# A change to a kernel

A Trainium2 kernel in Tile. Each change is traced through the code before it is run; then its result is given, and at the end why.

## The inputs

From the reference program:

~~~python
D_MODEL = 1024
BATCH = 1
SEQ = 256
DEPTH = 2
HEAD_DIM = 64
A_HEADS = 8
A_KV = 2
B_HEADS = 8
B_KV = 2
C_HEADS = 16
D_FF = 2816
GRID_W = 64
Q_BLOCK = 128
WINDOW = 128
NA_KH = 8
NA_KW = 16
ROPE_THETA = 10000.0
EPS = 1e-6
EVEN_IN = (A_HEADS + 2 * A_KV + B_HEADS + 2 * B_KV) * HEAD_DIM
EVEN_OUT = (A_HEADS + B_HEADS) * HEAD_DIM
ODD_IN = 3 * C_HEADS * HEAD_DIM
ODD_OUT = C_HEADS * HEAD_DIM
NEG_INF = -1e30
kernel_name = "hybrid_axial_window_neighbourhood_encoder"
_drawn_inputs = setup_inputs
def setup_inputs(seed: int = 0) -> dict:
    key = jax.random.key(seed)
    ks = iter(jax.random.split(key, 32))
    f32 = jnp.float32
    n_even = (DEPTH + 1) // 2
    n_odd = DEPTH // 2
    def w(shape, fan_in):
        return jax.random.normal(next(ks), shape, f32) * (fan_in ** -0.5)
    def gain(shape):
        return 1.0 + 0.1 * jax.random.normal(next(ks), shape, f32)
    return {
        "x": jax.random.normal(next(ks), (BATCH, SEQ, D_MODEL), f32),
        "ffn1_norm": gain((DEPTH, D_MODEL)),
        "ffn1_w_gate": w((DEPTH, D_MODEL, D_FF), D_MODEL),
        "ffn1_w_up": w((DEPTH, D_MODEL, D_FF), D_MODEL),
        "ffn1_w_down": w((DEPTH, D_FF, D_MODEL), D_FF),
        "mix_norm": gain((DEPTH, D_MODEL)),
        "ffn2_norm": gain((DEPTH, D_MODEL)),
        "ffn2_w_gate": w((DEPTH, D_MODEL, D_FF), D_MODEL),
        "ffn2_w_up": w((DEPTH, D_MODEL, D_FF), D_MODEL),
        "ffn2_w_down": w((DEPTH, D_FF, D_MODEL), D_FF),
        "even_w_in": w((n_even, D_MODEL, EVEN_IN), D_MODEL),
        "a_q_norm": gain((n_even, HEAD_DIM)),
        "a_k_norm": gain((n_even, HEAD_DIM)),
        "b_sink": 0.5 * jax.random.normal(next(ks), (n_even, B_HEADS), f32),
        "even_w_out": w((n_even, EVEN_OUT, D_MODEL), EVEN_OUT),
        "odd_w_qkv": w((n_odd, D_MODEL, ODD_IN), D_MODEL),
        "c_rel_bias": 0.1 * jax.random.normal(next(ks), (n_odd, C_HEADS, 2 * NA_KH - 1, 2 * NA_KW - 1), f32),
        "odd_w_out": w((n_odd, ODD_OUT, D_MODEL), ODD_OUT),
        "final_norm": gain((D_MODEL,)),
    }
def setup_inputs(seed=0):
    import zlib
    import numpy as np
    out = dict(_drawn_inputs(seed))
    spreads = {}
    factors = {'a_q_norm': 7.02, 'a_k_norm': 7.752, 'b_sink': 42.889, 'c_rel_bias': 3.317}
    for name, (base, spread) in spreads.items():
        noise = np.random.default_rng([zlib.crc32(name.encode()), seed]).standard_normal(out[name].shape)
        drawn = base * np.exp(spread * noise) if base else spread * noise
        out[name] = __import__('jax').numpy.asarray(drawn.astype(out[name].dtype))
    for name, factor in factors.items():
        out[name] = (out[name] * factor).astype(out[name].dtype)
    return out
~~~

## The kernel

This version passes the check below. Parts that the changes do not touch are left out, as marked.

~~~python
from contextlib import ExitStack
from functools import partial
import numpy as np
import concourse.bass as bass
import concourse.tile as tile
from concourse import mybir
F32 = mybir.dt.float32
F32R = mybir.dt.float32r
BF16 = mybir.dt.bfloat16
AF = mybir.ActivationFunctionType
ALU = mybir.AluOpType
AX = mybir.AxisListType
PSUM = bass.MemoryType.PSUM
P = 128
T = 256
NT = 2
D = 1024
KD = D // P
FF = 2816
HD = 64
GRID_W = 64
ROWS = T // GRID_W
EPS = 1e-6
THETA = 10000.0
NEG = -1e30
SCALE = HD ** -0.5
FF_CHUNKS = [512, 512, 512, 512, 384, 384]
DOWN = {
    0: "p0 p1 p2 s3 p4 s5 p6 s7 p8 p10 p9",
    2: "p0 p2 p1 p3 s5 p4 s7 p10 s8 p6 p9",
    3: "p0 p2 s5 s3 p10 s8 p4 p1 s6 p9 p7",
    5: "p3 p0 s2 s5 p4 s1 p9 s7 s8 p6 p10",
}
FIT = {"wp": 7, "sum": 3}
RAWS = 3
RATE = {0: 0.6, 2: 0.68, 3: 0.51, 5: 0.68}
DOWN_RATE = {0: 1.24, 2: 1.38, 3: 1.32, 5: 1.2}
ENDS = {0: [0.43, 0], 2: [0.4, 1], 3: [0.34, 3], 5: [0.26, 2]}
EVEN_RATE = [0.38, 0.48, 0.48, 0.48, 0.5]
ODD_RATE = [0.51, 0.41, 0.51, 0.49, 0.51, 0.39, 0.49, 0.51]
HELD = 2
X_WAIT = 5
R_WAIT = 3
GLU_WAIT = 14
NAT_WAIT = 2
ROPE_WAIT = [3, 3]
KB_WAIT = {
    "a": [8, 7],
    "b": [8, 9],
}
KA_WAITS = [[1, 6], [0, 5]]
QA_WAIT = [9, 9]
ROWS, ROWS_WAIT = 4, 30
BIAS_WAIT, BIAS_GAP = 4, [0, 3]
EVEN_GAP = {
    "a": [2, 2, 2, 2, 2, 2, 2, 2],
    "b": [2, 2, 2, 3, 2, 2, 3, 2],
}
ODD_GAP = [[7, 4, 4, 4, 4, 4, 4, 4], [3, 3, 5, 3, 3, 3, 5, 4]]
EVEN_WAITS = {
    "a": [[2, 3, 4, 0], [0, 3, 3, 1, 1, 1], [2, 3, 4, 0], [0, 3, 3, 1, 1, 0], [2, 3, 2, 0], [0, 3, 3, 1, 0, 0], [3, 4, 3, 0], [1, 3, 3, 1, 3, 0]],
    "b": [[1, 3, 3, 0], [0, 3, 2, 0, 0, 2], [1, 3, 2, 1], [0, 3, 0, 0, 3, 2], [2, 3, 2, 2], [0, 3, 2, 0, 0, 1], [0, 3, 2, 0], [0, 2, 2, 0, 0, 1]],
}
ODD_WAITS = [
    [[2, 4, 5, 4], [4, 5, 5, 3, 1, 2], [2, 4, 5, 4], [2, 5, 5, 5, 1, 2], [2, 4, 5, 4], [2, 6, 3, 3, 1, 2], [2, 4, 7, 4], [2, 4, 6, 3, 0, 2]],
    [[0, 2, 4, 4], [4, 3, 3, 5, 0, 3], [0, 4, 4, 4], [4, 3, 3, 6, 0, 2], [0, 4, 4, 6], [4, 2, 3, 5, 0, 2], [0, 4, 4, 4], [4, 2, 1, 5, 0, 0]],
]
SEVEN = {
    0: {2: 3},
    2: {1: 3, 3: 2},
    3: {1: 2, 3: 2},
    5: {2: 3},
}
AHEAD_RATE = {
# ... lines 75 to 79 left out
SEVEN_RATE = {
# ... lines 81 to 85 left out
SEVEN_WAIT = {
# ... lines 87 to 91 left out
SEVEN_GAP = {
# ... lines 93 to 97 left out
WARM = 6
FILL = [1, 2]
SQ_WAIT = [4, 8]
AHEAD_START = 8
FIRST = [1, 1, 2, 2, 2]
FILLER = 112
HALF = [slice(0, HD), slice(HD, P)]
ROW = 224
BANKS = {"pj": 2, "s": 3, "o": 1, "tp": 2}
ORDERED = {
    mybir.EngineType.PE, mybir.EngineType.Activation, mybir.EngineType.DVE, mybir.EngineType.SP, mybir.EngineType.Pool
}
class Split:
    def __init__(self, raw, uses, first=False, narrow=False, kind="wp", then=None):
        self.raw, self.first, self.narrow, self.kind, self.then = raw, first, narrow, kind, then
        n = raw.shape[1]
        self.left = sum(uses[i % len(uses)] for i in range(n))
        self.parts, self.made = None, 0
    def step(self):
        return 1 if self.narrow else self.raw.shape[1]
class Piece:
    def __init__(self, split, i):
        self.split, self.i, self.w = split, i, split.raw.shape[-1]
def constants():
    f = np.float32
    def angles(pos, dim):
        inv = f(THETA) ** (-np.arange(0, dim, 2, dtype=f) / f(dim))
        a = pos.astype(f)[:, None] * inv[None, :]
        return np.cos(a), np.sin(a)
# ... lines 127 to 153 left out
def pairs(stage):
    return [({"p": "plain", "s": "strassen"}[o[0]], int(o[1:])) for o in DOWN[stage].split()]
class Stage:
    def __init__(self, n):
        self.n, self.hT, self.r = n, [[], []], [None, None]
class Trunk:
    def __init__(self, ctx, tc, a, out):
        self.ctx, self.tc, self.nc, self.a, self.out = ctx, tc, tc.nc, a, out
        pool = lambda name, bufs, **kw: ctx.enter_context(tc.tile_pool(name=name, bufs=bufs, **kw))
        self.one = pool("one", 1)
        self.ph = None
        self.raw = pool("raw", RAWS)
# ... lines 166 to 169 left out
        self.rate = RATE[0]
        self.tasks, self.last, self.last_v = [], [], [[], []]
        self.units, self.whole, self.queue, self.due, self.half = self.plan(), [], [], 0, None
        self.live = {kind: 0 for kind in FIT}
        self.hts = {}
    def name(self, s):
        self.n += 1
        return f"{s}_{self.n}"
    def bank(self, tag):
        return self.acc.tile([P, 512], F32, tag=tag, name=self.name(tag), bufs=BANKS[tag])
    def t(self, shape, tag, bufs=1, dtype=F32):
        return self.ph.tile(shape, dtype, tag=tag, name=self.name(tag), bufs=bufs)
    def little(self, shape, tag, bufs=1):
        return self.two.tile(shape, F32, tag=tag, name=self.name(tag), bufs=bufs)
    def phase(self, body, *args):
        with self.tc.tile_pool(name=self.name("phase"), bufs=1, reuse_waits="tile") as self.ph:
            body(*args)
    def spawn(self, gen, wait=0):
        task = [wait, gen]
        self.tasks.append(task)
        return task
    def start(self, gen):
        task = self.spawn(gen)
        self.step(task)
        return task
    def step(self, task):
        try:
            task[0] = next(task[1])
        except StopIteration:
            self.tasks.remove(task)
            task[1] = None
    def finish(self, task):
        while task[1] is not None:
            self.tick(False)
    def tick(self, supply=True):
        self.low()
        for task in list(self.tasks):
            task[0] -= 1
            if task[0] <= 0 and task[1] is not None:
                self.step(task)
        if supply:
            self.due += self.rate
            n = self.whole[0].step() if self.whole else 1
            if self.due >= n and self.room():
                self.due = min(self.due - n, n)
                self.supply()
    def room(self):
        if not self.whole:
            return False
        split = self.whole[0]
        return split.made > 0 or self.live[split.kind] < FIT[split.kind]
    def plan(self):
        a = self.a
        def columns(w2d, spans, units=None, kind="narrow"):
            w = sum(n for _, n in spans)
            k = 0
            for nk in units or (4, 4):
                pieces, o = [], 0
                for c0, n in spans:
                    src = w2d[k * P : (k + nk) * P, c0 : c0 + n].rearrange("(k p) n -> p k n", p=P)
                    pieces.append(((slice(0, P), slice(0, nk), slice(o, o + n)), src))
                    o += n
                yield pieces, nk, w, [2], kind
                k += nk
        def ffn(n, l, stage):
            c0 = 0
            for ci, w in enumerate(FF_CHUNKS):
                first = stage == 0 and c0 == 0
                if ci in SEVEN[stage]:
                    for k in range(0, KD, 2):
                        pieces = []
                        for i, name in enumerate(("_w_gate", "_w_up")):
                            src = a[n + name][l][k * P : (k + 2) * P, c0 : c0 + w].rearrange("(k p) n -> p k n", p=P)
                            pieces.append(((slice(0, P), slice(0, 2), slice(i * w, i * w + w)), src))
                        yield pieces, 2, D, [2], "strassen" if k >= KD - 2 * SEVEN[stage][ci] else "wide"
                    c0 += w
                    continue
                yield from columns(a[n + "_w_gate"][l], [(c0, w)], FIRST if first else None, "narrow" if first else "wide")
                yield from columns(a[n + "_w_up"][l], [(c0, w)], None, "wide")
                c0 += w
            for i, (kind, pair) in enumerate(pairs(stage)):
                src = a[n + "_w_down"][l][2 * pair * P : 2 * (pair + 1) * P, :].rearrange("(k p) n -> p k n", p=P)
                uses = [2, 3 if stage == 5 and i >= len(pairs(stage)) - HELD else 2]
                yield [(slice(0, P), src)], 2, D, uses, "wide" if kind == "plain" else kind
        def even():
            w_in, w_out = a["even_w_in"][0], a["even_w_out"][0]
            for spans in ([(512, 256), (1280, 256)], [(768, 512)], [(0, 512)]):
                yield from columns(w_in, spans)
            for g in (1, 0):
                for nh in range(2):
                    pieces = []
                    for s in range(2):
                        r0 = g * 512 + s * 256
                        src = w_out[r0 : r0 + 256, nh * 512 : nh * 512 + 512].rearrange("(j p) n -> p j n", p=HD)
                        pieces.append((slice(64 * s, 64 * s + 64), src))
                    yield pieces, 4, 512, [2], "narrow"
        def odd():
            w_qkv, w_out = a["odd_w_qkv"][0], a["odd_w_out"][0]
            for g in range(2):
                for i in (1, 0, 2):
                    yield from columns(w_qkv, [(i * D + g * 512, 512)])
            for g in range(2):
                for nh in range(2):
                    src = w_out[g * 512 : g * 512 + 512, nh * 512 : nh * 512 + 512].rearrange("(j p) n -> p j n", p=P)
                    yield [(slice(0, P), src)], 4, 512, [2], "narrow"
        yield from ffn("ffn1", 0, 0)
        yield from even()
        yield from ffn("ffn2", 0, 2)
        yield from ffn("ffn1", 1, 3)
        yield from odd()
        yield from ffn("ffn2", 1, 5)
    def load(self):
        unit = next(self.units, None)
        if unit is None:
            return
        pieces, nk, w, uses, kind = unit
        if nk * w > 512:
            raw = self.raw.tile([P, nk, w], F32, tag="raw", name=self.name("raw"))
        else:
            raw = self.t([P, nk, w], "raw", 2)
        for sl, src in pieces:
            self.nc.sync.dma_start(raw[sl], src)
        halves = lambda t: t.rearrange("p (a w) -> p a w", a=2)
        if kind == "strassen":
            self.coming(self.strassen(raw, halves))
        else:
            views = [halves(raw[:, k, :]) for k in range(nk)] if w == D else [raw[:, k : min(k + 2, nk), :] for k in range(0, nk, 2)]
            self.coming([Split(view, uses, n == 0, kind == "narrow") for n, view in enumerate(views)])
    def coming(self, splits):
        self.whole += splits
        self.queue += [Piece(split, i) for split in splits for i in range(split.raw.shape[1])]
    def strassen(self, raw, halves):
# ... lines 302 to 305 left out
        def all_sums():
            two = splits[2].raw = self.t([P, 2, 512], "two")
            add(two, second[:, 1:2, :].to_broadcast([P, 2, 512]), halves(flat[:, 512:1536]))
            add(b12, two[:, 1, :], b22)
            add(b11, b12, b21)
        splits = [
            Split(second[:, 0:1, :], [1], True, then=all_sums),
            Split(first, [1]),
            Split(first, [1], kind="sum"),
# ... lines 315 to 317 left out
    def supply(self):
# ... lines 319 to 323 left out
        if split.parts is None:
            if split.first:
                self.load()
            if split.kind == "wp":
                split.parts = [self.wp.tile([P, 2, 512], F32R, tag=n, name=self.name(n)) for n in ("hi", "lo")]
# ... lines 329 to 331 left out
            self.live[split.kind] += 1
        sl = slice(split.made, split.made + split.step())
        self.high_part(split.parts[0][:, sl], split.raw[:, sl])
        split.made = sl.stop
# ... lines 336 to 338 left out
    def low(self):
        if self.half is None:
            return
        split, sl = self.half
        self.half = None
        hi, lo = split.parts
        self.low_part(lo[:, sl], split.raw[:, sl], hi[:, sl])
        if split.then is not None:
            split.then()
            split.then = None
    def take(self, n):
        while len(self.queue) < n:
            self.load()
        got, self.queue = self.queue[:n], self.queue[n:]
        return got
    def mm(self, ps, lh, piece, first, last, sl=slice(None), on=False):
        split = piece.split
        while split.made <= piece.i:
# ... lines 357 to 366 left out
        self.tick()
    def high_part(self, hi, src):
        self.nc.scalar.activation(hi, src, AF.Copy)
    def low_part(self, lo, src, hi):
        self.nc.vector.tensor_tensor(lo, src, hi.bitcast(F32), op=ALU.subtract)
    def rstd(self, ss, n, width):
        nc = self.nc
        v = self.two.tile([P, 16], F32, tag="var", name=self.name("var"))
        nc.vector.tensor_scalar(v[:, :n], ss, 1.0 / width, EPS, op0=ALU.mult, op1=ALU.add)
        r = self.two.tile([P, 16], F32, tag=f"rstd{n}", name=self.name("rstd"), bufs=4)
        nc.gpsimd.tensor_tensor(r[:, :n], v[:, :n], self.mhalf[:, :n], op=ALU.pow)
        return r
    def row_rstd(self, tt, dest):
        nc = self.nc
        ss = self.two.tile([P, 2], F32, tag="ss", name=self.name("ss"))
        for i in range(2):
            sq = self.one.tile([P, 512], F32, tag="sq", name=self.name("sq"))
            nc.scalar.activation(sq, self.x[tt][:, i * 512 : i * 512 + 512], AF.Square, accum_out=ss[:, i : i + 1])
            yield 1
        s = self.two.tile([P, 1], F32, tag="s1", name=self.name("s1"))
        nc.vector.tensor_tensor(s, ss[:, 0:1], ss[:, 1:2], op=ALU.add)
        dest[tt] = self.rstd(s, 1, D)[:, 0:1]
    def part_h(self, tb, tt, i, k, j):
        if (i, tt) not in self.hts:
            self.hts[i, tt] = [self.one.tile([P, KD, P], F32R, tag=f"hT{tt}{p}", name=self.name(f"t{p}")) for p in "hl"]
        hi, lo = (t[:, k, :] for t in self.hts[i, tt])
        gain = self.gains[:, i * KD + k : i * KD + k + 1]
        self.nc.scalar.activation(hi, tb[:, j * P : j * P + P], AF.Copy, scale=gain)
        return hi, lo
    def part_l(self, tb, tt, i, k, j, hl):
        gain = self.gains[:, i * KD + k : i * KD + k + 1]
        self.nc.vector.scalar_tensor_tensor(
            hl[1], tb[:, j * P : j * P + P], gain, hl[0].bitcast(F32), op0=ALU.mult, op1=ALU.subtract
        )
    def prepare(self, tt, i, half, dest):
        nc = self.nc
        tb = self.bank("tp")
        for j in range(4):
            b = half * 4 + j
            nc.tensor.transpose(tb[:, j * P : (j + 1) * P], self.x[tt][:, b * P : (b + 1) * P], self.ident)
        yield 1
        his = [self.part_h(tb, tt, i, half * 4 + j, j) for j in range(4)]
        yield 1
        for j, hl in enumerate(his):
            self.part_l(tb, tt, i, half * 4 + j, j, hl)
        dest += his
    def ready(self, tt):
        while len(self.now.hT[tt]) < KD:
            self.tick(False)
        return self.now.hT[tt]
    def rstd_of(self, tt):
        while self.now.r[tt] is None:
            self.tick(False)
        return self.now.r[tt]
    def turned(self, src, n=4):
        tb = self.bank("tp")
        for i in range(n):
            self.nc.tensor.transpose(tb[:, i * P : (i + 1) * P], src[:, i * P : (i + 1) * P], self.ident)
        return tb
    def split_psum(self, tb, n, tag, dest):
        hi = self.t([P, n, P], f"{tag}h", 1, F32R)
        lo = self.t([P, n, P], f"{tag}l", 1, F32R)
        flat = lambda t: t.rearrange("p a b -> p (a b)")
        self.high_part(flat(hi), tb[:, : n * P])
        yield 1
        self.low_part(flat(lo), tb[:, : n * P], flat(hi))
        dest += [(hi[:, i, :], lo[:, i, :]) for i in range(n)]
    def stack_q(self, tb, tag, bufs, dest):
        X = [self.t([P, 4 * P], f"{tag}{s}", bufs, F32R) for s in range(2)]
        for s in range(2):
            self.high_part(X[s][HALF[s]], tb[HALF[s]])
        yield 1
        for s in range(2):
            self.low_part(X[s][HALF[1 - s]], tb[HALF[s]], X[s][HALF[s]])
        dest += [[X[s][:, b * P : b * P + P] for s in range(2)] for b in range(4)]
    def stack_k(self, tb, Z, X):
        for s in range(2):
            self.high_part(Z[s][HALF[s]], tb[HALF[s]])
        yield 1
        for s in range(2):
            self.nc.gpsimd.tensor_copy(X[s][HALF[1 - s]], Z[s][HALF[s]].bitcast(F32))
            self.low_part(X[s][HALF[s]], tb[HALF[s]], Z[s][HALF[s]])
    def keys_tiles(self, shape, name, bufs=1):
        Z, X = ([self.t(shape, f"{name}{kind}{s}", bufs, F32R) for s in range(2)] for kind in "zx")
        for s in range(2):
            self.nc.gpsimd.memset(Z[s][HALF[1 - s]].bitcast(F32), 0.0)
        return Z, X
    def project(self, hT, pieces, tag):
        ps = self.bank(tag)
        n = len(pieces)
        for k in range(n):
            self.mm(ps[:, : pieces[k].w], hT[k], pieces[k], k == 0, k == n - 1)
        return ps
    def add_to_x(self, tt, sl, ps, scale, last=True):
        nxt = self.next
        if nxt.n < 6:
            yield 1
        x = self.x[tt][:, sl.start : sl.start + ps.shape[-1]]
        self.nc.vector.scalar_tensor_tensor(x, ps, scale, x, op0=ALU.mult, op1=ALU.add)
        if last:
            self.after(tt, sl, nxt)
    def first_gates(self, W):
        nc, now = self.nc, self.now
        ps = [self.bank("s") for _ in range(NT)]
        turned = []
        def turn(j):
            banks = [self.bank("pj" if j % 2 else "tp") for _ in range(NT)]
            for tt in range(NT):
                if j + tt == 1 and j == 0:
                    self.warm(FILL[0])
                for i in range(2):
                    k = 2 * j + i
                    nc.tensor.transpose(banks[tt][:, i * P : i * P + P], self.x[tt][:, k * P : k * P + P], self.ident)
            return banks
        def parts(j, banks):
            for tt in range(NT):
                now.hT[tt] += [self.part_h(banks[tt], tt, 0, 2 * j + i, i) for i in range(2)]
            for i in range(2):
                self.supply()
                for tt in range(NT):
                    self.part_l(banks[tt], tt, 0, 2 * j + i, i, now.hT[tt][2 * j + i])
                self.low()
        parts(0, turn(0))
        self.warm(FILL[1])
        self.due = -AHEAD_START * RATE[0]
        for tt in range(NT):
            self.spawn(self.row_rstd(tt, now.r), SQ_WAIT[tt])
        for j in range(KD // 2):
            if j + 1 < KD // 2:
                banks = turn(j + 1)
                parts(j + 1, banks)
            for k in (2 * j, 2 * j + 1):
                for tt in range(NT):
                    self.mm(ps[tt], now.hT[tt][k], W[k], k == 0, k == KD - 1)
        return ps
    def ffn(self):
# ... lines 503 to 505 left out
        down = pairs(self.now.n)
        tasks = []
        paired = {2 * pair: [] for kind, pair in down if kind == "strassen"}
        sums = {}
        def silu(tt, w, g, s):
            yield 1
            nc.scalar.activation(s[:, :w], g[:, :w], AF.Silu, scale=self.rstd_of(tt))
        def glu(tt, f0, w, u, s):
            yield 1
            m = self.t([P, 512], "glu", 2)
            nc.vector.scalar_tensor_tensor(m[:, :w], u[:, :w], self.now.r[tt], s[:, :w], op0=ALU.mult, op1=ALU.mult)
            yield GLU_WAIT
            yield from transposed(tt, f0, w, m)
        def transposed(tt, f0, w, m):
            n = w // P
            tb = self.turned(m, n)
            yield 1
            pairs = [f for f in range(f0, f0 + n) if f in paired and f + 1 < f0 + n]
            parts = []
            for f in pairs:
                yield from quarters(tt, f, tb, f - f0)
            if tt == 1 and f0 + n - 2 in pairs:
                n -= 1
            yield from self.split_psum(tb, n, f"g{tt}_{f0}_", parts)
            for j, part in enumerate(parts):
                gT[tt][f0 + j] = part
            for f in pairs if tt == 1 else []:
                yield from sums_of(f)
        def quarters(tt, f, tb, at):
            block = lambda i: tb[:, (at + i) * P : (at + i + 1) * P]
            if tt == 0:
                paired[f] = self.t([P, 4, P], "quarters")
                nc.scalar.activation(paired[f][:, 0:2, :].rearrange("p a b -> p (a b)"), tb[:, at * P : (at + 2) * P], AF.Copy)
                return
            q = paired[f]
            nc.scalar.activation(q[:, 2, :], block(0), AF.Copy)
            yield 1
            nc.vector.tensor_tensor(
                q[:, 3:1:-1, :], block(1).unsqueeze(1).to_broadcast([P, 2, P]), q[:, 1:3, :], op=ALU.subtract
            )
        def sums_of(f):
            k = paired[f]
            nc.vector.tensor_tensor(k[:, 1, :], k[:, 2, :], k[:, 1, :], op=ALU.subtract)
            nc.vector.tensor_tensor(k[:, 0, :], k[:, 1, :], k[:, 0, :], op=ALU.add)
            yield 1
            hi, lo = (self.t([P, 4, P], f"k{f}{p}", 1, F32R) for p in "hl")
            self.high_part(hi, k)
            yield 1
            self.low_part(lo, k, hi)
            sums[f] = [(hi[:, i, :], lo[:, i, :]) for i in (3, 2, 1, 0)]
        K = []
        sevens = SEVEN[self.now.n]
        most = max(sevens.values())
        def x_sums():
            yield SEVEN_WAIT[self.now.n]
            gap = SEVEN_GAP[self.now.n]
            X = []
            for tt in range(NT):
                while len(self.now.hT[tt]) < KD:
                    yield 1
                x = self.t([P, 2, 512], ("shi", "slo")[tt], FIT["sum"], F32R).bitcast(F32)
                X.append(x.rearrange("p a (k t) -> p (a k) t", t=P)[:, : 2 * most, :])
                hi, lo = (t.bitcast(F32)[:, KD - 2 * most :, :] for t in self.hts[self.now.n, tt])
                nc.vector.tensor_tensor(X[tt], hi, lo, op=ALU.add)
                yield gap
            k0, k1, k2, k3 = (X[tt][:, i::2, :] for tt in range(NT) for i in range(2))
            for o, x, y, op in [
                (k2, k3, k2, ALU.subtract), (k3, k3, k1, ALU.subtract), (k1, k2, k1, ALU.subtract), (k0, k1, k0, ALU.add)
            ]:
                nc.vector.tensor_tensor(o, x, y, op=op)
                yield gap
            places = [(f"g0_{sum(FF_CHUNKS[:ci]) // P}_", FF_CHUNKS[ci] // P) for ci in range(max(sevens), len(FF_CHUNKS))]
            if len(places) < 4:
                places.append((f"k{max(paired)}", 4))
            for (tag, n), k in zip(places, (k0, k1, k2, k3)):
                hi, lo = (self.t([P, n, P], tag + p, 1, F32R)[:, :most, :] for p in "hl")
                self.high_part(hi, k)
                yield gap
                self.low_part(lo, k, hi)
                K.append([(hi[:, q, :], lo[:, q, :]) for q in range(most)])
        def seven_gates(f0, w, pairs7):
            while len(K) < 4:
                self.tick(False)
            self.rate = SEVEN_RATE[self.now.n]
            h, M, c = self.now.hT, {}, {}
            op = nc.vector.tensor_tensor
            def copy():
                yield 1
                c["m"] = self.t([P, 512], "glu", 2)
                nc.scalar.activation(c["m"], M["1"], AF.Copy)
            def common():
                yield 1
                while "m" not in c:
                    yield 1
                w = self.t([P, 512], "silu", 2)
                op(w, M["6"], c["m"], op=ALU.add)
                yield 1
                y = self.t([P, 512], "glu", 2)
                op(y, M["5"], w, op=ALU.subtract)
                yield 1
                nc.vector.scalar_tensor_tensor(w, M["7"], -1.0, w, op0=ALU.mult, op1=ALU.add)
                c["y"], c["w"] = y, w
            def first_gate():
                yield 1
                while "m" not in c:
                    yield 1
                s = self.t([P, 512], "silu", 2)
                op(s, M["00"], c["m"], op=ALU.add)
                yield 1
                nc.scalar.activation(s, s, AF.Silu, scale=self.now.r[0])
                c["s"] = s
            def up(tt, o, u, s):
                nc.vector.scalar_tensor_tensor(o, u, self.now.r[tt], s, op0=ALU.mult, op1=ALU.mult)
                yield GLU_WAIT
                yield from transposed(tt, f0, w, o)
            def rest():
                yield 1
                while "s" not in c or "w" not in c:
                    yield 1
                y, z, m = c["y"], c["w"], c["m"]
                op(y, M["01"], y, op=ALU.add)
                yield 1
                tasks.append(self.start(up(0, y, y, c["s"])))
                yield 1
                op(m, M["10"], z, op=ALU.add)
# ... lines 631 to 634 left out
                if "11" in M:
                    op(z, M["11"], z, op=ALU.add)
                    yield 1
                tasks.append(self.start(up(1, m, z, m)))
            def product(name, lh, piece, first, last):
                self.mm(M[name], lh, piece, first, last)
            n7 = KD // 2 - pairs7
            M.update((name, self.bank(tag)) for name, tag in [("00", "s"), ("01", "s"), ("10", "s")])
            if n7:
                M["11"] = self.bank("o")
            for q in range(KD // 2):
                k, first, last = 2 * q, q == n7, q == KD // 2 - 1
                if q < n7:
                    pieces = self.take(4)
                    for i in range(2):
                        for n, piece in enumerate(pieces[2 * i : 2 * i + 2]):
                            for tt in range(NT):
                                product(f"{tt}{n}", h[tt][k + i], piece, k + i == 0, tt == n == 1 and i == 1 and q + 1 == n7)
                    continue
                b11, b21, b22, t7, t5, t8, t6 = self.take(7)
                if first:
                    for task in tasks:
                        self.finish(task)
                    M.update((name, self.bank(tag)) for name, tag in [("1", "pj"), ("5", "pj"), ("7", "tp")])
                    M["6"] = self.bank("tp" if n7 else "o")
                j = q - (KD // 2 - most)
                product("1", h[0][k + 1], b11, first, last)
                if last:
                    self.start(copy())
                product("00", h[0][k], b21, q == 0, last)
                if last:
                    tasks.append(self.start(first_gate()))
                product("01", K[0][j], b22, q == 0, last)
                product("7", K[3][j], t7, first, last)
                product("5", K[2][j], t5, first, last)
                product("10", h[1][k], t8, q == 0, last)
                product("6", K[1][j], t6, first, last)
            self.start(common())
            tasks.append(self.start(rest()))
        f0 = 0
        self.spawn(x_sums())
        for ci, w in enumerate(FF_CHUNKS):
            if ci in sevens:
                seven_gates(f0, w, sevens[ci])
                f0 += w // P
                continue
            self.rate = (AHEAD_RATE if ci + 1 in sevens else RATE)[self.now.n]
            tags = ["pj", "s", "s", "pj"] if ci - 1 in sevens else ["s", "s", "pj", "pj"]
            G = self.take(KD)
            S = []
            if self.now.n + ci == 0:
                both = self.first_gates(G)
            for tt in range(NT):
                g = both[tt] if self.now.n + ci == 0 else self.project(self.ready(tt), G, tags[tt])
                S.append(self.t([P, 512], "silu", 2))
                self.start(silu(tt, w, g, S[tt]))
            U = self.take(KD)
            for tt in range(NT):
                u = self.project(self.now.hT[tt], U, tags[NT + tt])
                tasks.append(self.start(glu(tt, f0, w, u, S[tt])))
            f0 += w // P
        W = {}
        parts = [[slice(0, 512), slice(512, 1024)] for _ in range(NT)]
        if self.next.n == 6:
            self.last_gain = self.t([P, D], "last_gain")
            self.nc.sync.dma_start(self.last_gain, self.a["final_norm"].partition_broadcast(P))
            parts[1] = [slice(0, 512), slice(512, 896), slice(896, 1024)]
        Y = [[self.bank(("o", "pj")[i] if tt == 0 else "s") for i in range(2)] for tt in range(NT)]
        begun = set()
        def use(f, tt, sl, last=False, to=None):
            while f not in gT[tt]:
                self.tick(False)
            i = sl.start // 512
            at = slice(sl.start % 512, (sl.stop - 1) % 512 + 1)
            if to is not None:
                self.mm(to, gT[tt][f], W[f][i], f == held[0], last, at)
                return
            self.mm(Y[tt][i][:, at], gT[tt][f], W[f][i], (tt, i) not in begun, last, at)
            begun.add((tt, i))
        M = {}
        def seven(pair, first, last):
            b11, b21, b22, t7, t5, t8, t6 = self.take(7)
            if first:
                for task in tasks:
                    self.finish(task)
                self.rate = DOWN_RATE[self.now.n]
            f = 2 * pair
            while f not in sums:
                self.tick(False)
            def temp(name, tag, lh, piece):
                if first:
                    M[name] = self.bank(tag)
                self.mm(M[name], lh, piece, first, last)
            d3, d1, d2, d4 = sums[f]
            temp("1", "pj", gT[0][f + 1], b11)
            self.mm(Y[0][0], gT[0][f], b21, False, False)
            self.mm(Y[0][1], d4, b22, False, False)
            temp("7", "tp", d3, t7)
            temp("5", "s", d1, t5)
            self.mm(Y[1][0], gT[1][f], t8, False, False)
            temp("6", "tp", d2, t6)
        def combine():
            op = nc.vector.scalar_tensor_tensor
            x = lambda tt, i: self.x[tt][:, i * 512 : i * 512 + 512]
            more = lambda o, y: nc.vector.tensor_tensor(o, o, y, op=ALU.add)
            yield 1
            c = self.t([P, 512], "silu", 2)
            nc.scalar.activation(c, M["1"], AF.Copy, scale=0.5)
            op(x(0, 0), M["1"], 0.5, x(0, 0), op0=ALU.mult, op1=ALU.add)
            yield 1
            v = self.t([P, 512], "silu", 2)
            op(v, M["6"], 0.5, c, op0=ALU.mult, op1=ALU.add)
            yield 1
            w = self.t([P, 512], "glu", 2)
            op(w, M["7"], -0.5, v, op0=ALU.mult, op1=ALU.add)
            yield 1
            y = self.t([P, 512], "silu", 2)
            op(y, M["5"], 0.5, v, op0=ALU.mult, op1=ALU.subtract)
            yield 1
            more(x(0, 1), y)
            z = self.t([P, 512], "glu", 2)
            yield 1
            op(z, M["5"], 0.5, w, op0=ALU.mult, op1=ALU.subtract)
# ... lines 758 to 760 left out
            more(x(1, 1), z)
        order = [i for i, (kind, _) in enumerate(down) if kind == "strassen"]
        for i, (kind, pair) in enumerate(down[:-HELD]):
            if kind == "strassen":
                seven(pair, i == order[0], i == order[-1])
# ... lines 766 to 769 left out
            for f in (2 * pair, 2 * pair + 1):
                W[f] = self.take(2)
                for tt in range(NT):
                    for half in range(2):
                        use(f, tt, slice(half * 512, half * 512 + 512))
        if self.next.n == 6:
            last = [self.t([P, 2, 512], "shi", FIT["sum"], F32R) for _ in range(NT)]
            self.last = [t.bitcast(F32).rearrange("p a w -> p (a w)") for t in last]
        held = [f for _, pair in down[-HELD:] for f in (2 * pair, 2 * pair + 1)]
        for f in held:
            W[f] = self.take(2)
        for tt in range(NT):
            for sl in parts[tt]:
# ... lines 783 to 786 left out
    def attend(self, qT, has_q, kT, v, has_v, tag, dest, gap, waits, norm, sink=None, bias=None, scale=None):
        nc = self.nc
        pT, sums, exs = {}, {}, {}
        def pair(tt, b0, s):
# ... lines 791 to 795 left out
            S = self.scores(tt, b0, s, qT(tt), kT, sink is not None)
            yield next(wait)
            src, m, by = self.maxima(S, tt, b0, s, sink, bias, scale)
            if e is not None:
                nc.gpsimd.tensor_tensor(e[:, s, :], sink[:, s * 4 + b0 : s * 4 + b0 + 2], m, op=ALU.add)
            yield next(wait)
            p = self.exps(src, m, by, sums[tt, b0][:, s, :])
            if e is not None:
                nc.scalar.activation(e[:, s, :], e[:, s, :], AF.Exp)
# ... lines 805 to 814 left out
            O = self.bank("o")[:, : 2 * P]
# ... lines 816 to 820 left out
        for tt in range(NT):
            for b0 in (0, 2):
                for s in range(2):
# ... lines 824 to 826 left out
                    yield gap[tt * 4 + b0 + s]
        while len(dest[NT - 1]) < 4:
            yield 1
    def weigh(self, O, b0, v, *pT):
        for i in range(2):
            for kc in range(2):
                for s in range(2):
                    self.nc.tensor.matmul(
                        O[64 * s : 64 * s + 64, i * P : i * P + P],
                        v(b0 + i, s, kc),
                        pT[s][:, i, kc, :],
                        start=(kc == 0),
                        stop=(kc == 1),
                    )
    def scores(self, tt, b0, s, qT, kT, masked):
        nc = self.nc
        S = self.bank("s").rearrange("p (h k) -> p h k", h=2)
        for i in range(2):
            q, (kz, kx) = qT[b0 + i][s], kT(b0 + i)
            nc.tensor.matmul(S[:, i, :], q, kz[s], start=True, stop=False)
            nc.tensor.matmul(S[:, i, :], q, kx[s], start=False, stop=not masked)
            if masked:
                far = 1 - tt
                nc.tensor.matmul(S[:, i, far * P : far * P + P], self.ident16, self.far[tt], start=False, stop=True)
        return S
    def maxima(self, S, tt, b0, s, sink, bias, scale):
        nc = self.nc
        m = self.little([P, 2], "m", 6)
        src, by = S, [1.0, 1.0]
        if bias is None:
            nc.vector.tensor_reduce(m, S, axis=AX.X, op=ALU.max, negate=True)
        else:
            grid = lambda t: t.rearrange("p (m k) -> p m k", k=GRID_W)
            src = self.t([P, 2, T], "p", 4)
            for i in range(2):
                nc.vector.tensor_tensor_reduce(
                    grid(src[:, i, :]), grid(S[:, i, :]), bias(tt, b0 + i, s), 1.0, NEG, ALU.add, ALU.max, m[:, i : i + 1]
                )
            mm = m
# ... lines 866 to 873 left out
        if sink is not None:
# ... lines 875 to 877 left out
            nc.vector.scalar_tensor_tensor(m, sk, -1.0, mm, op0=ALU.mult, op1=ALU.min)
        return src, m, by
    def exps(self, src, m, by, sums):
        nc = self.nc
        p = self.t([P, 2, T], "p", 4) if src.space == PSUM else src
        for i in range(2):
            nc.scalar.activation(
                p[:, i, :], src[:, i, :], AF.Exp, bias=m[:, i : i + 1], scale=by[i], accum_out=sums[:, i : i + 1]
            )
        return p
    def normalise(self, p, sums, e, eng):
        nc = self.nc
        if e is not None:
            tot = self.little([P, 2], "tot", 6)
            nc.vector.tensor_tensor(tot, sums, e, op=ALU.add)
            sums = tot
        r = self.little([P, 2], "r", 6)
        nc.vector.reciprocal(r, sums)
        for i in range(2):
            eng.tensor_scalar(p[:, i, :], p[:, i, :], r[:, i : i + 1], 1.0, op0=ALU.mult, op1=ALU.mult)
    def transposed(self, p):
        nc = self.nc
        tb = self.bank("tp")
        for i in range(2):
            for kc in range(2):
                o = (i * 2 + kc) * P
                nc.tensor.transpose(tb[:, o : o + P], p[:, i, kc * P : kc * P + P], self.ident)
        return tb
    def rope(self, eng, dst, x, heads, axial, C, S, r=None):
# ... lines 907 to 909 left out
        def times(o, i, t):
            if r is None:
                eng.tensor_tensor(o, i, t, op=ALU.mult)
            else:
                eng.scalar_tensor_tensor(o, i, r, t, op0=ALU.mult, op1=ALU.mult)
        times(t1, x, b(C))
        for ax in range(axial):
            w = HD // axial
            for half in range(2):
                o = slice(ax * w + half * w // 2, ax * w + (half + 1) * w // 2)
                i = slice(ax * w + (1 - half) * w // 2, ax * w + (2 - half) * w // 2)
                times(t2[:, :, o], x[:, :, i], b(S)[:, :, o])
        if heads == 8:
# ... lines 923 to 927 left out
    def squares(self, x, n, r):
        sq = self.t([P, n, HD], f"sq{n}", 2)
        flat = lambda t: t.rearrange("p a b -> p (a b)")
        self.nc.scalar.activation(flat(sq), flat(x), AF.Square, scale=r)
        return sq
    def head_rstd(self, sq, n):
        ss = self.little([P, n], f"ssq{n}", 2)
        self.nc.vector.tensor_reduce(ss, sq, axis=AX.X, op=ALU.add)
        return self.rstd(ss, n, HD)[:, :n]
    def even(self, sink):
# ... lines 938 to 949 left out
        by = [None, None]
        made = {"a": [], "b": []}
        def keys(g, tt, ps):
# ... lines 953 to 969 left out
            yield 1
            at = slice(tt * P, tt * P + P)
            yield from self.stack_k(tb[:, :P], *([t[:, at] for t in tiles] for tiles in kT[g]))
        def queries(g, tt, ps):
# ... lines 974 to 990 left out
        def heads(g):
            return self.attend(
                lambda tt: qT[g][tt],
                lambda tt, b0: len(made[g]) > 2 + tt and all(task[1] is None for task in made[g][: 3 + tt]),
                lambda b: kT[g],
                lambda b, s, kc: vv[g][kc][:, s * HD : s * HD + HD],
                lambda: True,
                f"oT{g}",
                oT[g],
# ... lines 1000 to 1004 left out
            )
        def both():
            yield from heads("b")
            yield from heads("a")
        self.rate = next(rates)
        W = self.take(KD)
        for tt in range(NT):
            ps = self.project(self.ready(tt), W, "s")
            for g in "ba":
                made[g].append(self.start(keys(g, tt, ps)))
        attention = None
        for g in "ba":
            self.rate = next(rates)
            W = self.take(KD)
            for tt in range(NT):
                ps = self.project(self.now.hT[tt], W, "pj")
                made[g].append(self.start(queries(g, tt, ps)))
                if attention is None:
                    attention = self.start(both())
        self.out_proj([oT["b"], oT["a"]], attention, rates)
    def out_proj(self, oT, attention, rates):
        for g in range(2):
            self.rate = next(rates)
            W = self.take(8)
            for tt in range(NT):
                ps = [self.bank("pj") for _ in range(2)]
                for half in range(2):
                    while len(oT[g][tt]) < 2 * half + 2:
                        self.tick(False)
                    for nh in range(2):
                        for k in (2 * half, 2 * half + 1):
                            self.mm(ps[nh], oT[g][tt][k], W[nh * 4 + k], k == 0, k == 3)
                        if half == 1:
                            sl = slice(nh * 512, nh * 512 + 512)
                            self.start(self.add_to_x(tt, sl, ps[nh], 1.0, g == 1))
        self.finish(attention)
    def fetch_row(self, rel, n):
        row = self.little([P, 2, ROW], "rows", ROWS)
        for j in range(2):
            off = 2 * n * 465 + (5 - j) * 31 - 48
            src = bass.AP(rel.tensor, rel.offset + off, [[1, 64], [465, 2], [1, 5 * 31 + 64]])
            self.nc.sync.dma_start(row[64 * j : 64 * j + 64, :, 0 : 5 * 31 + 64], src)
        self.rows.append(row)
    def first_rows(self, rel):
        for n in range(ROWS):
            yield ROWS_WAIT
            self.fetch_row(rel, n)
    def bias_tables(self, rel, tables, read):
        nc = self.nc
        yield BIAS_WAIT
        for n in range(8):
# ... lines 1056 to 1058 left out
            for i in range(2):
# ... lines 1060 to 1063 left out
                if i == 0:
                    yield BIAS_GAP[n // 4]
            tables.append(bias)
            if n + ROWS < 8:
                self.fetch_row(rel, n + ROWS)
            yield BIAS_GAP[n // 4]
    def odd(self, rel):
# ... lines 1071 to 1076 left out
        def bias(g, tt, b, s):
            read[4 * g + b] += 1
            return tables[4 * g + b][:, s, 2 - 2 * tt : 6 - 2 * tt, ::-1]
        def natural(i, tt, ps, dst):
# ... lines 1081 to 1090 left out
            if i == 0:
                yield from self.stack_q(tb, "oqT", 3, dst)
                return
            at = slice(tt * P, tt * P + P)
            tb = tb.rearrange("p (b t) -> p b t", b=4)
            yield from self.stack_k(tb, *([t[:, :, at] for t in tiles] for tiles in dst))
        def values(tt, ps, vv):
            yield 1
            v = self.t([P, 512], f"ov{tt}", 2)
            nc.scalar.activation(v, ps, AF.Copy, scale=self.now.r[tt])
            vv.append(v)
        def heads(g, qT, kT, vv):
            return self.attend(
                lambda tt: qT[tt],
                lambda tt, b0: (
                    len(made[g]) > 2 + tt
                    and all(task[1] is None for task in made[g][: 3 + tt])
                    and len(tables) > 4 * g + b0 + 1
                ),
                lambda b: [[t[:, b, :] for t in tiles] for tiles in kT],
                lambda b, s, kc: vv[kc][:, (2 * b + s) * HD : (2 * b + s + 1) * HD],
                lambda: len(vv) == NT,
                f"ot{g}_",
                oT[g],
# ... lines 1115 to 1118 left out
            )
        def both():
            yield from groups[0]
            while len(groups) == 1:
                yield 1
            yield from groups[1]
        for g in range(2):
# ... lines 1126 to 1128 left out
            for i in (1, 0, 2):
                self.rate = next(rates)
                W = self.take(KD)
                for tt in range(NT):
                    ps = self.project(self.ready(tt), W, "pj")
                    if i == 2:
                        self.start(values(tt, ps, vv))
                        continue
                    dst = qT[tt] if i == 0 else kT
                    made[g].append(self.start(natural(i, tt, ps, dst)))
                if i == 0:
                    groups.append(heads(g, qT, kT, vv))
                    if g == 0:
                        attention = self.start(both())
        self.out_proj(oT, attention, rates)
    def after(self, tt, sl, nxt):
# ... lines 1145 to 1155 left out
        v = self.two.tile([P, 1], F32, tag="last_v", name=self.name("v"), bufs=6)
        if (tt, h) in ((0, 1), (1, 0)):
# ... lines 1158 to 1176 left out
    def last_r(self, v):
        r = self.two.tile([P, 1], F32, tag="last_r", name=self.name("r"))
        self.nc.gpsimd.tensor_tensor(r, v, self.mhalf[:, 0:1], op=ALU.pow)
        return r
    def rows_out(self, tt, r, scaled):
        y = self.last[tt]
        self.nc.scalar.activation(y[:, scaled], y[:, scaled], AF.Copy, scale=r)
        out = self.out.rearrange("b s d -> (b s) d")[tt * P : tt * P + P, :]
        for queue, part in ((self.nc.sync, slice(512, D)), (self.nc.scalar, slice(0, 512))):
            queue.dma_start(out[:, part], y[:, part])
    def next_stage(self):
        self.now, self.next = self.next, Stage(self.next.n + 1)
    def tables(self):
        nc = self.nc
        yield 30
        self.tab = self.even_pool.tile([P, NT, 6, HD], F32, tag="tab", name="tab")
        nc.sync.dma_start(self.tab, self.a["c_tab"].rearrange("p (t i d) -> p t i d", t=NT, i=6))
        m16 = self.even_pool.tile([P, 4 * P], BF16, tag="m16", name="m16")
        nc.gpsimd.tensor_copy(m16[:, 0:P], self.ident)
        far = self.even_pool.tile([P, 2 * P], F32, tag="far", name="far")
# ... lines 1197 to 1202 left out
        gq = self.even_pool.tile([P, 2, HD], F32, tag="gq", name="gq")
        nc.sync.dma_start(gq[:, 0, :], self.a["a_q_norm"][0].partition_broadcast(P))
        nc.sync.dma_start(gq[:, 1, :], self.a["a_k_norm"][0].partition_broadcast(P))
        self.gtab = self.even_pool.tile([P, NT, 4, HD], F32, tag="gtab", name="gtab")
        nc.gpsimd.tensor_scalar(gq[:, 0, :], gq[:, 0, :], SCALE, 1.0, op0=ALU.mult, op1=ALU.mult)
        for tt in range(NT):
# ... lines 1209 to 1218 left out
    def run(self):
        nc, a, one = self.nc, self.a, self.one
        zeros = one.tile([P, 512], F32, tag="sq", name="zeros")
# ... lines 1222 to 1224 left out
        def warm(n):
            for _ in range(n):
                nc.tensor.matmul(nothing, zero16[:, :P], zero16, start=True, stop=True)
# ... lines 1228 to 1231 left out
        mats = self.mats = one.tile([P, 2 * P], F32, tag="mats", name="mats")
# ... lines 1233 to 1235 left out
        self.x = [one.tile([P, D], F32, tag=f"x{tt}", name=f"x{tt}") for tt in range(NT)]
        xin = a["x"].rearrange("b s d -> (b s) d")
        def load_x(queue, c0, c1):
            for tt in range(NT):
                queue.dma_start(self.x[tt][:, c0:c1], xin[tt * P : tt * P + P, c0:c1])
# ... lines 1241 to 1255 left out
        with self.tc.tile_pool(name="tables", bufs=1, reuse_waits="tile") as self.even_pool:
# ... lines 1257 to 1269 left out
_INS = [
# ... lines 1271 to 1274 left out
def kernel(**inputs):
# ... lines 1276 to 1284 left out
    for n, v in {**given, **fixed}.items():
        arrays[f"in_{n}"] = v
        args[n] = nc.dram_tensor(f"in_{n}", v.shape, mybir.dt.from_np(v.dtype), kind="ExternalInput").ap()
    out = nc.dram_tensor("out_0", (1, T, D), F32, kind="ExternalOutput").ap()
# ... lines 1289 to 1294 left out
~~~

## The check

Each version is built for the chip and then run in the instruction-level simulator with its race detector on. The run must end, and the outputs must be finite and agree with the reference within bounds. A version can fail by a data race, a semaphore race, a deadlock, NaN or inf, wrong values, a read of memory that it has not written, or a refusal by the build. The simulator fills memory that was never written with NaN and refuses most reads of bytes that still belong to an earlier tile. Tile gives a tile its slot at its first write; tiles of one tag take their slots in the order in which the code first writes them, while other ready work may be reordered; a deadlock over slots is found when the kernel is built.

## Change 1, to the kernel above

~~~diff
--- before.py
+++ after.py
@@ -24,7 +24,8 @@
 THETA = 10000.0
 NEG = -1e30
 SCALE = HD ** -0.5
-FF_CHUNKS = [512, 512, 512, 512, 384, 384]
+FF_CHUNKS = [512, 512, 512, 512, 512]
+FF_MIXED = 256
 DOWN = {
     0: "p0 p1 p2 s3 p4 s5 p6 s7 p8 p10 p9",
     2: "p0 p2 p1 p3 s5 p4 s7 p10 s8 p6 p9",
@@ -247,6 +248,12 @@
                 yield from columns(a[n + "_w_gate"][l], [(c0, w)], FIRST if first else None, "narrow" if first else "wide")
                 yield from columns(a[n + "_w_up"][l], [(c0, w)], None, "wide")
                 c0 += w
+            for k in range(0, KD, 4):
+                pieces = []
+                for i, name in enumerate(("_w_gate", "_w_up")):
+                    src = a[n + name][l][k * P : (k + 4) * P, c0 : c0 + FF_MIXED].rearrange("(k p) n -> p k n", p=P)
+                    pieces.append(((slice(0, P), slice(0, 4), slice(i * FF_MIXED, (i + 1) * FF_MIXED)), src))
+                yield pieces, 4, 2 * FF_MIXED, [2], "wide"
             for i, (kind, pair) in enumerate(pairs(stage)):
                 src = a[n + "_w_down"][l][2 * pair * P : 2 * (pair + 1) * P, :].rearrange("(k p) n -> p k n", p=P)
                 uses = [2, 3 if stage == 5 and i >= len(pairs(stage)) - HELD else 2]
@@ -575,6 +582,8 @@
                 nc.vector.tensor_tensor(o, x, y, op=op)
                 yield gap
             places = [(f"g0_{sum(FF_CHUNKS[:ci]) // P}_", FF_CHUNKS[ci] // P) for ci in range(max(sevens), len(FF_CHUNKS))]
+            for f in sorted(paired, reverse=True)[: max(3 - len(places), 0)]:
+                places.append((f"k{f}", 4))
             if len(places) < 4:
                 places.append((f"k{max(paired)}", 4))
             for (tag, n), k in zip(places, (k0, k1, k2, k3)):
@@ -693,6 +702,12 @@
                 u = self.project(self.now.hT[tt], U, tags[NT + tt])
                 tasks.append(self.start(glu(tt, f0, w, u, S[tt])))
             f0 += w // P
+        w, V = FF_MIXED, self.take(KD)
+        for tt in range(NT):
+            both = self.project(self.now.hT[tt], V, "s")
+            s = self.t([P, 512], "silu", 2)
+            self.start(silu(tt, w, both, s))
+            tasks.append(self.start(glu(tt, f0, w, both[:, w:], s)))
         W = {}
         parts = [[slice(0, 512), slice(512, 1024)] for _ in range(NT)]
         if self.next.n == 6:
~~~

### Trace

1. The diff, hunk by hunk.
 - `FF_CHUNKS` becomes five chunks of 512, and `FF_MIXED = 256` is new. Chunk starts, `g..` tags and the range feeding `places` move.
 - `plan().ffn` yields two new units, k 0..3 and 4..7, each a `raw` tile [P, 4, 512] with gate in columns 0:256 and up in 256:512, kind "wide".
 - `x_sums`: up to `3 - len(places)` tags `k{f}` are appended before the existing `k{max(paired)}` entry. This touches SBUF tags of `self.t` with bufs 1.
 - `ffn` body: `take(KD)`, one projection per token tile into bank tag "s", then `silu` on the left half and `glu` on the right half.

2. Does the width still cover FF? 5·512 + 256 = 2816, which is right. In blocks of P this is 20 + 2 = 22, the same as before (16 + 3 + 3). After the loop `f0 = 20`, so the mixed chunk fills gT[20] and gT[21], which pair 10 needs. Closed.

3. Does the order of supply match the order of `take`? `plan` yields the mixed units after the chunks and before the down units. `take(KD)` comes after the chunk loop and before any `W[f] = self.take(2)`. Two units of 4 rows with w = 512 give 2·2 splits of `raw[:, k : k + 2, :]`, which is 8 pieces of width 512. The test `if w == D` is false (512 against 1024), so the else branch is taken. In the DMA, destination [128, 4, 256] meets source "p k n" of [128, 4, 256]. Closed.

4. Are the mixed operands legal? `project` writes a 512-column fp32 bank, exactly 2 KiB, with one first and one last matmul. `silu` reads `g[:, :256]`. `glu` reads `both[:, 256:][:, :256]` from PSUM and `s` from SBUF, so one tensor input is in PSUM. It is multiplied by `self.now.r[tt]`, and `silu` has already asked `rstd_of(tt)` for it. Arguments are passed by value, so rebinding `both` and `s` in the second trip does no harm. Tag "s" has 3 banks and two are taken here. `Y` takes more later, and those wait for the `glu` readers, which need only matmuls already issued. Closed.

5. Can a strassen pair straddle a chunk? `transposed` demands `f + 1 < f0 + n`. With starts 0, 4, 8, 12, 16, 20 every even f has f + 1 in the same chunk. Stage 2 has s5, s7, s8, so f = 10, 14, 16, all covered. Stage 3 has 10, 6, 16, 12, all covered. Stage 0 has 6, 10, 14, all covered. The `n -= 1` case (f = 14 with f0 = 12) drops only gT[1][15], which `seven` never reads. Closed.

6. `places` in stage 0: `SEVEN[0]` is {2: 3}, so max is 2 and the range is 2, 3, 4. That gives `g0_8_`, `g0_12_`, `g0_16_`, each with 4 blocks. `max(3 - 3, 0)` is 0, so nothing is added by the new loop. The length is 3 < 4, so `k14` is appended. Four distinct tags result, with `most` = 3 ≤ 4. The real `k14` tile is made by `sums_of(14)` after chunk 3, and chunk 2's matmuls are the last readers of the K tile there. No trouble in stage 0. Stage 5 has the same key 2, with s2, s5, s1, s7, s8, so its fourth tag is `k16`, again distinct.

7. `places` in stage 2: `SEVEN[2]` is {1: 3, 3: 2}, so max is 3. The range is now 3, 4 and gives `g0_12_`, `g0_16_`. Before the change it had three entries. The new loop takes `sorted(paired, reverse=True)[:1]`, which is [16], and appends `("k16", 4)`. The length is then 3, so `if len(places) < 4` appends `k{max(paired)}`, and max(paired) is also 16. The list is `g0_12_`, `g0_16_`, `k16`, `k16`. Stage 3 repeats this: keys 1 and 3, paired {10, 6, 16, 12}, again `k16` twice.

8. What does the duplicate do? The zip makes K[2] from k2 in tiles `k16h`, `k16l`, and K[3] from k3 in new tiles of the same tags. `self.t([P, n, P], tag + p, 1, F32R)` gives one slot per tag. So the first write of K[3]'s hi, `self.high_part(hi, k)` on ScalarE, must wait until K[2]'s hi tile is released, after its last reader.

9. Who reads K[2]? `product("5", K[2][j], t5, first, last)` in `seven_gates`, for every strassen q of chunk 1 (q = 1, 2, 3) and again for chunk 3. `K` is built once per stage by `x_sums`, so K[2] is live until the chunk 3 gates are done. K[3] is read by `product("7", K[3][j], t7, ...)`, placed before product "5" in the same trip. `while len(K) < 4: self.tick(False)` puts the K[3] write ahead of all these matmuls in the code.

10. Is there a cycle? K[3] write → waits for the last "5" matmul of chunk 3 → that follows the "7" matmuls of chunk 1 on TensorE → those read K[3], so they wait for the K[3] write. This closes if TensorE keeps code order. The `ORDERED` set names PE and Activation; its use is not printed.

11. Could reordering rescue it by running every "5" before any "7"? The chunk 3 "5" products need banks of tag "pj" and "tp" reused from chunk 1. `M["7"]` of chunk 1 needs a "tp" bank, and `common` reads `M["7"]`, which needs the "7" products. Chunk 3's own `M["7"]` and `turned` banks queue in the same two-slot tag. Chunk 1's gT also goes through `turned` after `rest`, which needs `c["w"]` from `M["7"]`, and chunk 2's gates take banks freed only after `rest`. Weight slots are bounded too (`FIT` of 7 and 3), and un-run "7" products keep theirs. No reordering gets to chunk 3 with chunk 1's "7" undone, so the cycle stands without relying on `ORDERED`.

12. Forecast: the mixed chunk, its DMA pieces and its two half-bank readers hold up. The certain fault is in `x_sums` of stages 2 and 3, where one-slot tag `k16` is asked for two tiles alive together. It is a slot cycle, found when the kernel is built, ahead of any simulated value.

Verdict before the run: it deadlocks (chance of passing: 4 in 100).

### Result

The version deadlocked.

~~~text
DeadlockException: Deadlock detected!
Tile raw_709_3092 (needed by I-3093, InstDMACopy from kernel.py::298) is waiting for a slot of tag 'raw' of pool 'raw' (bufs=3); all of that tag's slots are held by raw_660_2877, raw_683_2977, raw_701_3046.
Tile k16h_741_3218 (needed by I-3220, InstActivation from kernel.py::376) is waiting for a slot of tag 'k16h' of pool 'phase_686' (bufs=1); all of that tag's slots are held by k16h_736_3206.
If the tiles on a line above must be live at the same time, raise bufs= for their tag or give some of them another tag.
  line 1304, in kernel: with tile.TileContext(nc, schedule_with_timeline_sim=True) as tc, ExitStack() as ctx:
~~~

## Trying a fix

Steps 7 and 8 found it: `k16h_741_3218` is the second tile of one-slot `k16h`, held by `k16h_736_3206`. The `raw` line is the supply stalled behind it. One slice now draws distinct pairs, 16 and 14 or 16 and 12, whose own sums follow chunk 3's gates.

~~~diff
--- before.py
+++ after.py
@@ -583,8 +583,6 @@
                 yield gap
             places = [(f"g0_{sum(FF_CHUNKS[:ci]) // P}_", FF_CHUNKS[ci] // P) for ci in range(max(sevens), len(FF_CHUNKS))]
-            for f in sorted(paired, reverse=True)[: max(3 - len(places), 0)]:
+            for f in sorted(paired, reverse=True)[: 4 - len(places)]:
                 places.append((f"k{f}", 4))
-            if len(places) < 4:
-                places.append((f"k{max(paired)}", 4))
             for (tag, n), k in zip(places, (k0, k1, k2, k3)):
                 hi, lo = (self.t([P, n, P], tag + p, 1, F32R)[:, :most, :] for p in "hl")
~~~

Stages 2 and 3 get four distinct tags, and stages 0 and 5 keep `k14` and `k16`. The borrowed `k14` and `k12` have their final shape, and `sums_of` writes them after chunk 3's products, so no reader waits behind its writer. No tag is added. The risk left is the mixed chunk: its first `glu` tile comes at tick 17 against a transpose at tick 15, a thin margin, and left-out lines could matter. Chance of passing: 84 in 100.

The patched version passed the check.

The run confirms that four distinct tags remove the deadlock; it does not single out the forecast's ticks 17 and 15, which rest partly on left-out lines of `mm`, and the patched version was not run on a chip. The patch cures the fault for the check and keeps the whole change. It gives up only the doubled fallback. A tag of its own for K[3] would also remove this cycle, at the price of SBUF space; whether it fits was not tried.

## Why change 1 failed

The rule comes from `self.t([P, n, P], tag + p, 1, F32R)`: each tag has one slot, so K tiles that are alive together need distinct tags. Before the change, six chunks gave three `g0_` tags in stages 2 and 3, and the single `k{max(paired)}` entry made the fourth.

On a chip. The build stops while the instructions are being ordered, so no program exists and nothing reaches a chip.

The trace in hindsight. Step 7 decided it; steps 8 to 10 followed it to the cycle.

Step 5 is false in "drops only gT[1][15]": f = 6 and f = 10 also end their chunks, as does f = 2 in stage 5, so gT[1][7], gT[1][11] and gT[1][3] are dropped too in the stages that pair them; `seven` reads none.

Step 9's "(q = 1, 2, 3)" fits stage 2; stage 3 has q = 2, 3.

Step 11 is false in 'products need banks of tag "pj" and "tp"': `M["5"]` takes "pj". Its "freed only after `rest`" fails too: the first "pj" bank can be freed once `copy` has read `M["1"]`, and an "s" bank once `first_gate` has read `M["00"]`.

The passing run of the patched version bears out the forecast of step 12, the mixed chunk included. The use of `ORDERED`, left out, stays open.

To carry over. When a constant that feeds a computed list of pool tags changes, write the list out for every stage and check that tiles alive together in one-slot tags get distinct names, above all where two fallbacks can append the same maximum.
